# Expert gating of the first quarter moved to half-group token products, with the half-step semaphore numbering rebased

A Trainium2 kernel in raw Bass, reviewed for correctness before it was run.

## The reference

~~~python
import jax, jax.numpy as jnp
from jax import lax
import numpy as np
D_MODEL = 1024
BATCH = 1
SEQ = 128
DEPTH = 2
DEC_BATCH = 1
DEC_SEQ = 256
PAST_LEN = 128
GRID_W = 64
N_A_LAYERS = (DEPTH + 1) // 2
N_C_LAYERS = DEPTH // 2
MIX_W = D_MODEL
A_W = MIX_W // 2
HD_A = 64
H_A = A_W // HD_A
W_LORA = 64
A_LORA = 64
G_LORA = 128
A_COLS = 3 * A_W + 2 * W_LORA + 2 * A_LORA + G_LORA
B_W = MIX_W - A_W
H_B = 4
GD_B = B_W // H_B
CHUNK = 128
AB_COLS = A_COLS + 2 * B_W
CONV_W = 31
CONV_HALF = CONV_W // 2
N_KEYS = 128
N_EXPERTS = N_KEYS * N_KEYS
PEER_HEADS = 8
PEER_TOPK = 16
D_QUERY = 256
D_HALF = D_QUERY // 2
PEER_BLOCK = 128
EPS = 1e-6
LN_EPS = 1e-5
GN_EPS = 64e-5
kernel_name = 'hybrid_rwkv7_gmlp_conformer_peer_dit_step'
def _rmsnorm(x, g):
    xf = x.astype(jnp.float32)
    y = xf * lax.rsqrt(jnp.mean(xf * xf, axis=-1, keepdims=True) + EPS)
    return (y * g.astype(jnp.float32)).astype(x.dtype)
def _layernorm(x, g, b, eps=LN_EPS):
    xf = x.astype(jnp.float32)
    m = jnp.mean(xf, axis=-1, keepdims=True)
    v = jnp.mean(jnp.square(xf - m), axis=-1, keepdims=True)
    return ((xf - m) * lax.rsqrt(v + eps) * g.astype(jnp.float32) + b.astype(jnp.float32)).astype(x.dtype)
def _modulation(cvec, w, b):
    return (jax.nn.silu(cvec) @ w + b)[:, None, :]
def _centred_shift(z):
    zp = jnp.pad(z, ((0, 0), (1, 1), (0, 0)))
    return 0.5 * (zp[:, :-2] + zp[:, 2:])
def _wkv_scan(r, w, k, v, a, b, s0, reverse):
    def step(S, inp):
        rt, wt, kt, vt, at, bt = inp
        sa = jnp.einsum('nhij,nhj->nhi', S, at)
        S = S * wt[:, :, None, :] + sa[..., None] * bt[:, :, None, :] + vt[..., None] * kt[:, :, None, :]
        return S, jnp.einsum('nhij,nhj->nhi', S, rt)
    xs = tuple(jnp.moveaxis(t, 1, 0) for t in (r, w, k, v, a, b))
    s_fin, y = lax.scan(step, s0.astype(jnp.float32), xs, reverse=reverse)
    return s_fin, jnp.moveaxis(y, 0, 1)
def _rwkv7_bidir(za, s0, i, p):
    n, T, _ = za.shape
    za = za.astype(jnp.float32)
    za = za + p['mu_a'][i] * (_centred_shift(za) - za)
    sizes = [A_W, A_W, A_W, W_LORA, W_LORA, A_LORA, A_LORA]
    splits = [int(s) for s in np.cumsum(sizes)]
    r, k, v, wlo_f, wlo_b, alo_f, alo_b, glo = jnp.split(za, splits, axis=-1)
    hs = lambda t: t.reshape(n, T, H_A, HD_A)
    g = jax.nn.sigmoid(glo) @ p['g2'][i]
    kk = hs(k * p['k_k'][i])
    kk = kk / jnp.maximum(jnp.sqrt(jnp.sum(kk * kk, axis=-1, keepdims=True)), 1e-12)
    y_sum = 0.0
    bonus = 0.0
    finals = []
    for d, (wlo, alo, rev) in enumerate(((wlo_f, alo_f, False), (wlo_b, alo_b, True))):
        w_log = -jax.nn.softplus(-(p['w0'][i, d] + jnp.tanh(wlo) @ p['w2'][i, d])) - 0.5
        decay = jnp.exp(-jnp.exp(w_log))
        a = jax.nn.sigmoid(p['a0'][i, d] + alo @ p['a2'][i, d])
        kd = k * (1.0 + (a - 1.0) * p['k_a'][i])
        s_fin, y = _wkv_scan(hs(r), hs(decay), hs(kd), hs(v), -kk, kk * hs(a), s0[:, d], rev)
        y_sum = y_sum + y
        bonus = bonus + jnp.sum(hs(r * kd * p['r_k'][i]), axis=-1, keepdims=True) * hs(v)
        finals.append(s_fin)
    m = jnp.mean(y_sum, axis=-1, keepdims=True)
    var = jnp.mean(jnp.square(y_sum - m), axis=-1, keepdims=True)
    gn = ((y_sum - m) * lax.rsqrt(var + GN_EPS)).reshape(n, T, A_W) * p['lnx_g'][i] + p['lnx_b'][i]
    out = (gn + bonus.reshape(n, T, A_W)) * g
    return out, jnp.stack(finals, axis=1)
def _chunk_gmlp(u, vb, i, p):
    n, T, _ = u.shape
    vb = _layernorm(vb.reshape(n, T, H_B, GD_B), p['lnv_g'][i].reshape(H_B, GD_B), p['lnv_b'][i].reshape(H_B, GD_B))
    vb = vb.reshape(n, T // CHUNK, CHUNK, H_B, GD_B)
    sp = jnp.einsum('gpq,ncqgd->ncpgd', p['w_s'][i], vb) + p['b_s'][i].T[None, None, :, :, None]
    return u * sp.reshape(n, T, B_W)
def _mixer_ab(h, i, p, s0):
    z = h @ p['w_in_ab'][i]
    za = z[..., :A_COLS]
    u = z[..., A_COLS:A_COLS + B_W]
    vb = z[..., A_COLS + B_W:]
    ya, s_fin = _rwkv7_bidir(za, s0, i, p)
    yb = _chunk_gmlp(u, vb, i, p)
    y = jnp.concatenate([ya.astype(h.dtype), yb.astype(h.dtype)], axis=-1) @ p['w_out_ab'][i]
    return y, s_fin
def _conformer_conv(h, i, p, seg_len):
    n, T, D = h.shape
    z = h @ p['w_pw1'][i] + p['b_pw1'][i]
    z = z[..., :D] * jax.nn.sigmoid(z[..., D:])
    segs = T // seg_len
    zr = z.reshape(n * segs, seg_len, D)
    zr = lax.conv_general_dilated(zr, p['conv_k'][i][:, None, :].astype(zr.dtype), window_strides=(1,),
                                  padding=((CONV_HALF, CONV_HALF),), dimension_numbers=('NWC', 'WIO', 'NWC'),
                                  feature_group_count=D) + p['conv_b'][i]
    z = _layernorm(zr.reshape(n, T, D), p['lnc_g'][i], p['lnc_b'][i])
    return jax.nn.silu(z) @ p['w_pw2'][i] + p['b_pw2'][i]
def _peer(h, l, p):
    n, T, D = h.shape
    wq = p['w_query'][l]
    sk = p['sub_keys'][l].astype(jnp.float32)
    eu = p['expert_u'][l]
    ev = p['expert_v'][l]
    def block(xb):
        P = xb.shape[0]
        q = (xb @ wq).reshape(P, PEER_HEADS, 2, D_HALF).astype(jnp.float32)
        s = jnp.einsum('phcd,ckd->phck', q, sk)
        sv, si = lax.top_k(s, PEER_TOPK)
        cand = (sv[:, :, 0, :, None] + sv[:, :, 1, None, :]).reshape(P, PEER_HEADS, PEER_TOPK * PEER_TOPK)
        cidx = (si[:, :, 0, :, None] * N_KEYS + si[:, :, 1, None, :]).reshape(P, PEER_HEADS, PEER_TOPK * PEER_TOPK)
        fv, fi = lax.top_k(cand, PEER_TOPK)
        eidx = jnp.take_along_axis(cidx, fi, axis=-1)
        gate = jax.nn.softmax(fv, axis=-1)
        ue = eu[eidx]
        ve = ev[eidx]
        act = jax.nn.gelu(jnp.einsum('phkd,pd->phk', ue, xb).astype(jnp.float32), approximate=False)
        return jnp.einsum('phk,phkd->pd', (gate * act).astype(xb.dtype), ve)
    out = lax.map(block, h.reshape(-1, PEER_BLOCK, D))
    return out.reshape(n, T, D)
def _layer(x, mod, l, p, s0, seg_len):
    sh1, sc1, gt1, sh2, sc2, gt2 = jnp.split(mod.astype(x.dtype), 6, axis=-1)
    h = _rmsnorm(x, p['norm1'][l]) * (1 + sc1) + sh1
    s_fin = None
    if l % 2 == 0:
        y, s_fin = _mixer_ab(h, l // 2, p, s0)
    else:
        y = _conformer_conv(h, l // 2, p, seg_len)
    x = x + gt1 * y
    h = _rmsnorm(x, p['norm2'][l]) * (1 + sc2) + sh2
    x = x + gt2 * _peer(h, l, p)
    return x, s_fin
def setup_inputs(seed: int = 0) -> dict:
    key = jax.random.key(seed)
    ks = iter(jax.random.split(key, 64))
    f32 = jnp.float32
    def nrm(shape, scale):
        return jax.random.normal(next(ks), shape, f32) * scale
    def uni(shape, lo, hi):
        return jax.random.uniform(next(ks), shape, f32, lo, hi)
    D = D_MODEL
    return {
        'x_prompt': nrm((BATCH, SEQ, D), 1.0),
        'x_sample': nrm((DEC_BATCH, DEC_SEQ, D), 1.0),
        'state_rwkv': nrm((DEC_BATCH, N_A_LAYERS, 2, H_A, HD_A, HD_A), 0.5),
        'c': nrm((DEC_BATCH, D), 1.0),
        'c_ctx': nrm((D,), 1.0),
        'w_mod': nrm((DEPTH, D, 6 * D), 0.5 * D ** -0.5),
        'b_mod': nrm((DEPTH, 6 * D), 0.02),
        'norm1': 1.0 + nrm((DEPTH, D), 0.02),
        'norm2': 1.0 + nrm((DEPTH, D), 0.02),
        'norm_f': 1.0 + nrm((D,), 0.02),
        'w_in_ab': nrm((N_A_LAYERS, D, AB_COLS), D ** -0.5),
        'mu_a': uni((N_A_LAYERS, A_COLS), 0.0, 1.0),
        'w0': nrm((N_A_LAYERS, 2, A_W), 0.5),
        'w2': nrm((N_A_LAYERS, 2, W_LORA, A_W), 0.5 * W_LORA ** -0.5),
        'a0': nrm((N_A_LAYERS, 2, A_W), 0.3),
        'a2': nrm((N_A_LAYERS, 2, A_LORA, A_W), 0.5 * A_LORA ** -0.5),
        'g2': nrm((N_A_LAYERS, G_LORA, A_W), G_LORA ** -0.5),
        'k_k': 0.85 + nrm((N_A_LAYERS, A_W), 0.05),
        'k_a': 1.0 + nrm((N_A_LAYERS, A_W), 0.05),
        'r_k': nrm((N_A_LAYERS, A_W), 0.1),
        'lnx_g': 1.0 + nrm((N_A_LAYERS, A_W), 0.02),
        'lnx_b': nrm((N_A_LAYERS, A_W), 0.02),
        'lnv_g': 1.0 + nrm((N_A_LAYERS, B_W), 0.02),
        'lnv_b': nrm((N_A_LAYERS, B_W), 0.02),
        'w_s': nrm((N_A_LAYERS, H_B, CHUNK, CHUNK), CHUNK ** -0.5),
        'b_s': 1.0 + nrm((N_A_LAYERS, H_B, CHUNK), 0.1),
        'w_out_ab': nrm((N_A_LAYERS, MIX_W, D), MIX_W ** -0.5),
        'w_pw1': nrm((N_C_LAYERS, D, 2 * D), D ** -0.5),
        'b_pw1': nrm((N_C_LAYERS, 2 * D), 0.02),
        'conv_k': nrm((N_C_LAYERS, CONV_W, D), CONV_W ** -0.5),
        'conv_b': nrm((N_C_LAYERS, D), 0.02),
        'lnc_g': 1.0 + nrm((N_C_LAYERS, D), 0.02),
        'lnc_b': nrm((N_C_LAYERS, D), 0.02),
        'w_pw2': nrm((N_C_LAYERS, D, D), D ** -0.5),
        'b_pw2': nrm((N_C_LAYERS, D), 0.02),
        'w_query': nrm((DEPTH, D, PEER_HEADS * D_QUERY), D ** -0.5),
        'sub_keys': nrm((DEPTH, 2, N_KEYS, D_HALF), D_HALF ** -0.5),
        'expert_u': nrm((DEPTH, N_EXPERTS, D), D ** -0.5),
        'expert_v': nrm((DEPTH, N_EXPERTS, D), 0.5),
    }
def reference(x_prompt, x_sample, state_rwkv, c, c_ctx, w_mod, b_mod, norm1, norm2, norm_f,
              w_in_ab, mu_a, w0, w2, a0, a2, g2, k_k, k_a, r_k, lnx_g, lnx_b, lnv_g, lnv_b, w_s, b_s, w_out_ab,
              w_pw1, b_pw1, conv_k, conv_b, lnc_g, lnc_b, w_pw2, b_pw2,
              w_query, sub_keys, expert_u, expert_v):
    p = dict(norm1=norm1, norm2=norm2, w_in_ab=w_in_ab, mu_a=mu_a, w0=w0, w2=w2, a0=a0, a2=a2, g2=g2,
             k_k=k_k, k_a=k_a, r_k=r_k, lnx_g=lnx_g, lnx_b=lnx_b, lnv_g=lnv_g, lnv_b=lnv_b, w_s=w_s, b_s=b_s,
             w_out_ab=w_out_ab, w_pw1=w_pw1, b_pw1=b_pw1, conv_k=conv_k, conv_b=conv_b, lnc_g=lnc_g,
             lnc_b=lnc_b, w_pw2=w_pw2, b_pw2=b_pw2, w_query=w_query, sub_keys=sub_keys,
             expert_u=expert_u, expert_v=expert_v)
    xc = x_prompt
    n_ctx, ctx_len = x_prompt.shape[0], x_prompt.shape[1]
    zero_state = jnp.zeros((n_ctx, 2, H_A, HD_A, HD_A), jnp.float32)
    ctx_states = []
    for l in range(DEPTH):
        mod = _modulation(c_ctx[None, :], w_mod[l], b_mod[l])
        xc, s_fin = _layer(xc, mod, l, p, zero_state, ctx_len)
        if s_fin is not None:
            ctx_states.append(s_fin)
    y_prompt = _rmsnorm(xc, norm_f)
    new_state_rwkv = jnp.stack(ctx_states, axis=1).astype(x_prompt.dtype)
    rows = x_sample.shape[1] // GRID_W
    xs = x_sample
    for l in range(DEPTH):
        mod = _modulation(c, w_mod[l], b_mod[l])
        s0 = state_rwkv[:, l // 2] if l % 2 == 0 else None
        xs, _ = _layer(xs, mod, l, p, s0, x_sample.shape[1] // rows)
    y_sample = _rmsnorm(xs, norm_f)
    return (y_prompt, y_sample, new_state_rwkv)
_drawn_inputs = setup_inputs
def setup_inputs(seed=0):
    import zlib
    import numpy as np
    out = dict(_drawn_inputs(seed))
    spreads = {}
    factors = {'state_rwkv': 6.107,
     'norm2': 17.428,
     'norm_f': 23.387,
     'lnx_g': 80.566,
     'lnx_b': 87.957,
     'lnv_g': 36.368,
     'lnv_b': 35.715,
     'b_pw1': 8.0,
     'conv_b': 6.481,
     'lnc_g': 98.987,
     'lnc_b': 93.74,
     'b_pw2': 65.926,
     'b_s': 2.9,
     'r_k': 4.348}
    for name, (base, spread) in spreads.items():
        noise = np.random.default_rng([zlib.crc32(name.encode()), seed]).standard_normal(out[name].shape)
        drawn = base * np.exp(spread * noise) if base else spread * noise
        out[name] = __import__('jax').numpy.asarray(drawn.astype(out[name].dtype))
    for name, factor in factors.items():
        out[name] = (out[name] * factor).astype(out[name].dtype)
    return out
~~~

## The kernel before

This version passed the check below.

Parts that the change does not touch are left out, as marked.

~~~python
from contextlib import ExitStack
import numpy as np
import concourse.bass as bass
from concourse import mybir
P = 128
D = 1024
DC = D // P
T_CTX, T_LAT = 128, 256
T = T_CTX + T_LAT
GROUPS = ((0, T_CTX), (T_CTX, T))
A_W = 512
HEAD = 64
NP_ = A_W // P
A_CH = 15
IN_CH = 23
CHUNK = 64
NCH = T // CHUNK
TS = T + 1
LAT0 = T_CTX + 1
CONV_W, HALO = 31, 15
ROW = 64
NROW = T // ROW
ROWP = ROW + 2 * HALO
DVE_TAPS = 19
POOL_TAPS = CONV_W - DVE_TAPS
TAP_STEP, TAP_ROUND = 4, 4
NK = 128
RING = 4
SPLIT = 4
IN_SPLIT = 3
QT = 4
JQ = NK // QT
GRP = T // JQ
SEQ_TILES = 16 + NK * 2
POOL_TILES = 16 + JQ + SPLIT
ALU = mybir.AluOpType
ACT = mybir.ActivationFunctionType
AX = mybir.AxisListType.X
# ... lines 39 to 42 left out
GATE_UP = 2.0 ** 14
U32 = mybir.dt.uint32
EPS, LN_EPS, GN_EPS = 1e-6, 1e-5, 64e-5
DECAY = float(np.exp(-0.5))
LOWEST = -3.4e38
SMALL = [
# ... lines 49 to 52 left out
MIXER = [
# ... lines 54 to 65 left out
SM, NSMALL = offsets(SMALL)
MX, NMIXER = offsets(MIXER)
STREAM = [("mod%d" % _k, DC) for _k in range(6)] + [("in", IN_CH), ("mod6", DC), ("mod7", DC), ("mod8", DC),
# ... lines 69 to 75 left out
N_DENSE = POS["peer1"] - SEQ_TILES
T_Q0, T_PW1, T_Q1 = N_DENSE0, N_DENSE0 + 16, N_DENSE + 16
EARLY = 2
def dense(n):
    return n + 1 - (SEQ_TILES if n >= POS["pw1"] else 0)
START = [("q", j) for j in range(16)] + [("u", j) for j in range(JQ)]
N_START = len(START)
ROUTED = N_START - 3
PHASES = (
# ... lines 85 to 105 left out
SEG = ((0, 0, T_CTX), (T_CTX, LAT0, T_LAT))
SCAN = (
# ... lines 108 to 110 left out
MOD_COL = 448
PARTS = ((0, 0), (0, 1), (1, 0))
LEVELS = (2, 4, 8, 16, 32)
# ... lines 114 to 130 left out
RW_JOBS = []
for _d in range(2):
    RW_JOBS += [(_d,) + j for j in pair_jobs(_d)] + [(_d,) + j for j in scan_jobs(_d)]
RW_AT = {j[:3]: i for i, j in enumerate(RW_JOBS)}
RW_EV = []
# ... lines 136 to 139 left out
def build_trunk(nc, x_t, small_d, mixer_d, w_tiles, e_u, e_v, y_t, s_new):
    ctx = ExitStack()
    with ctx:
        def sb(name, cols, dt=F32):
            return ctx.enter_context(nc.sbuf_tensor(name, [P, cols], dt))
        def sem(name):
            return ctx.enter_context(nc.semaphore(name))
# ... lines 147 to 155 left out
        IN_AT = 20032
        MROW = 2 * D
        ARENA = 44096 - NMIXER - DC * T - 4
        with ExitStack() as mixers:
            h_sb = mixers.enter_context(nc.sbuf_tensor("h_sb", [P, DC * T + 4], F32))
            smallm = mixers.enter_context(nc.sbuf_tensor("smallm", [P, NMIXER], F32))
            arena = mixers.enter_context(nc.sbuf_tensor("arena", [P, ARENA], F32))
        with ExitStack() as parts:
            parts.enter_context(nc.sbuf_tensor("before_parts", [P, DC * T + 4 + NMIXER + IN_AT], F32))
            in_split = parts.enter_context(nc.sbuf_tensor("in_split", [P, IN_SPLIT * 2 * D], F32R))
            in_h = parts.enter_context(nc.sbuf_tensor("in_h", [P, 2 * DC * T], F32R))
# ... lines 167 to 175 left out
        gate_t = sb("gate_t", 4 * T, F16)
        hot_i = sb("hot_i", 2 * GRP * P, F16)
        hot_j = sb("hot_j", GRP * JQ, F16)
        hot_g = sb("hot_g", GRP * 2 * JQ, F16)
        gate_sum = sb("gate_sum", GRP // 2 * JQ)
        QW = JQ * T
        gated = sb("gated", 2 * QW)
        bank = [ctx.enter_context(nc.psum_tensor("bank%d" % i, [P, 512], F32)) for i in range(8)]
        def sm(name, a=0, b=None):
            buf, at = (small, SM) if name in SM else (smallm, MX)
            o, n = at[name]
            return buf[:, o + a:o + (n if b is None else b)]
        def ar(o, n):
            assert o + n <= ARENA, (o, n)
# ... lines 190 to 283 left out
        ZP = o
        zp = ar(o, A_CH * (TS + 2)).rearrange("p (c t) -> p c t", t=TS + 2)
        GM = ZP + A_CH * (TS + 2)
# ... lines 287 to 321 left out
        CO = DC * NROW * ROWP
# ... lines 323 to 331 left out
        def pairs(ap):
            return ap.rearrange("p t (c u) -> p t c u", u=2)
        oh_i = hot_i[:, :].rearrange("p (s t i) -> p s t i", s=2, i=P)
        oh_j = hot_j[:, :].rearrange("p (t j) -> p t j", j=JQ)
        oh_g = hot_g[:, :].rearrange("p (t y j) -> p t y j", t=GRP, y=2)
        routeT = routes_t[:, :].rearrange("p (k t u) -> p k t u", t=T, u=2)
        gateT = gate_t[:, :].rearrange("p (y t u) -> p y t u", t=T, u=2)
# ... lines 339 to 380 left out
        def _(sp):
            def put(n, src, free, count):
                if free is not None:
                    sp.wait_ge(free, count)
                sl = n % RING
                sp.dma_start(ring[:, sl * D:(sl + 1) * D], src).then_inc(w_land[sl], 16)
            def load(n, src):
                m = n - RING
                if m < 0:
                    put(n, src, None, 0)
                elif m < N_DENSE0:
                    put(n, src, dense_used, dense(m))
                elif m < POS["pw1"]:
                    put(n, src, lo_ready, m - N_DENSE0 + 1)
                elif m < POS["peer1"]:
                    put(n, src, dense_used, dense(m))
                else:
                    put(n, src, lo_ready, SEQ_TILES + m - POS["peer1"] + 1)
            def experts(l, wq):
# ... lines 400 to 403 left out
                for first, uq, vq, _ in PHASES:
                    kinds = [(e_u, uq)] * (uq is not None) + [(e_v, vq)] * (vq is not None)
                    steps = 4 // len(kinds)
                    with sp.Fori(0, JQ // steps) as it:
# ... lines 408 to 488 left out
        def _(act):
# ... lines 490 to 499 left out
            def round_tile(l, e, it=None):
                n = POS["peer%d" % l] + e
                r, p_ = n % RING, (SEQ_TILES * l + e) % SPLIT
                i = 0 if it is None else it
                act.wait_ge(w_land[r], val(i, 16, 16 * (n // RING + 1)))
                act.wait_ge(tile_used, val(i, 4, SEQ_TILES * l + e + 1))
# ... lines 506 to 513 left out
            def norm_act(l, which, ready=None, count=None):
# ... lines 515 to 517 left out
                for c in range(DC):
                    if ready is not None:
                        act.wait_ge(ready, count(c))
                    act.activation(sq3[:, c, :], x3[:, c, :], ACT.Square).then_inc(sq_ready, 1)
# ... lines 522 to 584 left out
            for d in range(2):
# ... lines 586 to 602 left out
                for j, (dd, name, g, e) in enumerate(RW_JOBS):
                    if dd != d or e != "A":
                        continue
                    act.wait_ge(rw_mm, j + 1)
                    ps = bank[j % 8]
                    if name == "VTOK":
                        dst = vtok[:, g * 512:(g + 1) * 512]
                    elif name == "BTOK":
                        dst = btok[:, g * 512:(g + 1) * 512]
                    elif name == "KTOK":
                        dst = ktok[:, g * 512:(g + 1) * 512]
                    elif name[0] == "F":
                        dst = fm[:, g * 512:(g + 1) * 512]
                    elif name[:2] == "TR":
                        dst = dm[:, g * 512:(g + 1) * 512]
                    elif name == "X":
                        dst = xs_[:, :]
                    else:
# ... lines 621 to 626 left out
            act.wait_ge(st_in, 5)
            act.activation(gq, gy, ACT.Square).then_inc(act_ready, 1)
            for p in range(4):
                act.wait_ge(st_mm, 12 + p + 1)
                act.activation(gmean[:, p, :], bank[4 + p][:, 0:TS], ACT.Sqrt, bias=epsb[:, 2:3]).then_inc(st_rt, 1)
            norm_act(0, 1, res_done, lambda c: c + 1)
            def peer_act(l):
                E0, U0, V0, M0 = SEQ_TILES * l, NK * l, NK * l, NK * l
                for e in range(EARLY, SPLIT):
                    round_tile(l, e)
                for e, (kind, j) in enumerate(START):
                    act.wait_ge(tile_used, E0 + e + 1 + SPLIT)
                    if kind == "q":
                        if j >= 2:
                            act.wait_ge(s_mm, 16 * l + j - 1)
                        act.activation(q_sb[:, j % 2, :], bank[j % 2][:, 0:T], ACT.Copy).then_inc(q_evac, 1)
                    else:
                        act.activation(buf4[:, 0, j, :], bank[6 + j % 2][:, 0:T], ACT.Gelu).then_inc(gelu_done, 1)
                    round_tile(l, e + SPLIT)
                    if 1 <= e <= 16:
                        scores(l, e - 1)
                    if e == N_START - 8:
                        act.wait_ge(cand_max, l + 1)
                        act.activation(ge, ge, ACT.Exp).then_inc(e_ready, 1)
                    if e == ROUTED:
                        for k in range(3):
                            act.wait_ge(route_t, 3 * l + k + 1)
                            act.activation(routeT[:, k] if k < 2 else gateT[:, 0],
                                           bank[2 + k][:, 0:T].unsqueeze(2).to_broadcast([P, T, 2]), ACT.Copy)\
                               .then_inc(route_e, 1)
                for first, uq, vq, gq_ in PHASES:
                    w = 2 if uq is not None and vq is not None else 1
                    steps = 4 // w
                    H0 = 2 * JQ * l + JQ * (vq or 0)
                    def coef_hi(i, s):
                        v = val(i, steps, V0 + vq * JQ + s)
                        sl = s % 2
                        act.activation(cp4[:, sl, 0, :],
                                       buf4[:, vq % 2, bass.ds(val(i, steps, s), 1), :].rearrange("p o t -> p (o t)"),
                                       ACT.Copy).then_inc(chi, 1)
                    def body(i, last):
                        for s in range(steps):
                            e = first + w * s
                            if uq is not None:
                                act.wait_ge(tile_used, val(i, 4, E0 + e + 1 + SPLIT))
                                if vq is not None:
                                    act.wait_ge(clo, val(i, steps, V0 + vq * JQ + s + 1))
                                round_tile(l, e + SPLIT, it=i)
                                ub = 6 if vq is not None else (6, 5)[s % 2]
                                act.activation(buf4[:, uq % 2, bass.ds(val(i, steps, s), 1), :]
                                               .rearrange("p o t -> p (o t)"), bank[ub][:, 0:T], ACT.Gelu)\
                                   .then_inc(gelu_done, 1)
                                e += 1
                            if vq is not None:
                                if not (last and s == steps - 1):
                                    coef_hi(i, s + 1)
                                if not (last and vq == QT - 1):
                                    act.wait_ge(tile_used, val(i, 4, E0 + e + 1 + SPLIT))
                                    round_tile(l, e + SPLIT, it=i)
                                else:
                                    act.wait_ge(tile_used, val(i, 4, E0 + e + 1 + SPLIT))
                    if vq is not None:
                        act.wait_ge(mult_done, M0 + (vq + 1) * JQ + 2)
                        coef_hi(0, 0)
                    n = JQ // steps
                    with act.Fori(0, n - 1) as it:
                        body(it, False)
# ... lines 694 to 746 left out
        def _(pe):
# ... lines 748 to 761 left out
            def linear(n, out, rhs, ready=None, before=0):
                landed(n)
                for c in range(DC):
                    if ready is not None:
                        pe.wait_ge(ready, before + c + 1)
                    mm = pe.matmul(out, wt(n, c), rhs[c], start=(c == 0), stop=(c == DC - 1))
# ... lines 768 to 846 left out
            for d in range(2):
# ... lines 848 to 864 left out
                for j, (dd, name, g, e) in enumerate(RW_JOBS):
# ... lines 866 to 876 left out
                    if name in ("X", "U", "S", "Y"):
                        s = g
                        for ci, (chain, c) in enumerate(SCAN[d][s]):
                            which = 0 if chain == "lat" else 1
                            g3, w0 = c // 2, (c % 2) * 4
                            for p in range(4):
# ... lines 883 to 885 left out
                                for hp in range(2):
# ... lines 887 to 892 left out
                                    if name == "X":
# ... lines 894 to 898 left out
                                        mm = pe.matmul(out, un(lak), un(vtok), start=False, stop=True)
                                    elif name == "U":
                                        if p == 0 and hp == 0 and ci == 0:
                                            pe.wait_ge(rw_evA, RW_EV[RW_AT[(d, "X", s)]][1])
                                        mm = pe.matmul(out, un(dT), xs_[hh, col:col + 64], start=True, stop=True)
                                    elif name == "S":
                                        if p == 0 and hp == 0 and ci == 0:
                                            pe.wait_ge(rw_evA, RW_EV[RW_AT[(d, "U", s)]][1])
# ... lines 907 to 927 left out
                    for w in range(8):
                        for hp in range(2):
                            out = ps[H(hp), w * 64:w * 64 + 64]
                            if name == "LT":
                                a, b = tok(bt_, w, hp), tok(at_, w, hp)
                            elif name == "LAK":
                                a, b = tok(kt_, w, hp), tok(at_, w, hp)
                            elif name == "MRB":
                                a, b = tok(bt_, w, hp), tok(rt_, w, hp)
                            elif name == "MRK":
                                a, b = tok(kt_, w, hp), tok(rt_, w, hp)
                            elif name == "VTOK":
                                a, b = zs[H(hp), 8 + w % 4, tcol(2 * g + w // 4):tcol(2 * g + w // 4) + 64], eye[H(hp)]
                            elif name == "BTOK":
                                a, b = tok(bt_, w, hp), eye[H(hp)]
                            elif name == "KTOK":
                                a, b = tok(kt_, w, hp), eye[H(hp)]
                            elif name == "D0":
                                a, b = unit(em, w, hp), eye[H(hp)]
                            elif name[0] == "F":
                                a, b = unit(em, w, hp), unit(dm, w, hp)
                            elif name[:2] == "GT":
                                a, b = unit(fm, w, hp), unit(dT, w, hp)
                            else:
# ... lines 952 to 987 left out
            def peer_pe(l):
# ... lines 989 to 1001 left out
                    if 16 * l + j >= 2:
                        pe.wait_ge(s_evac, 16 * l + j - 1)
                    for b in range(3):
                        mm = pe.matmul(bank[2 + j % 2][:, b * P:(b + 1) * P], q_sb[:, j % 2, b * P:(b + 1) * P],
                                       sm("sk", (2 * l + c) * P, (2 * l + c + 1) * P), start=True, stop=True)
                    mm.then_inc(s_mm, 1)
                for e, (kind, j) in enumerate(START):
                    pe.wait_ge(lo_ready, E0 + e + 1)
                    if e == 0:
                        for c in range(DC - 1):
                            pe.wait_ge(lo_h, DC * l + c + 1)
                            product(e, bank[0][:, 0:T], [c])
                        pe.wait_ge(lo_h, DC * l + DC)
                        product(e, bank[0][:, 0:T], [DC - 1]).then_inc(tile_used, 1)
                        continue
                    if kind == "q":
                        if j >= 2:
                            pe.wait_ge(q_evac, 16 * l + j - 1)
                        product(e, bank[j % 2][:, 0:T], range(DC)).then_inc(tile_used, 1)
                    else:
                        pe.wait_ge(gelu_done, U0 + j + 1)
                        product(e, bank[6 + j % 2][:, 0:T], range(DC)).then_inc(tile_used, 1)
                    if 1 <= e <= 16:
                        score(e - 1)
                    if e == ROUTED:
                        pe.wait_ge(route, 7 * l + 7)
                        for k in range(3):
                            for b in range(3):
                                mm = pe.transpose(bank[2 + k][:, b * P:(b + 1) * P], routes[:, k, b, :], sm("ident"))
                            mm.then_inc(route_t, 1)
                for first, uq, vq, gq_ in PHASES:
                    w = 2 if uq is not None and vq is not None else 1
                    steps = 4 // w
                    H0 = 2 * JQ * l + JQ * (vq or 0)
                    if vq == 0:
                        pe.wait_ge(gelu_done, U0 + 2 * JQ + 2)
                        pe.wait_ge(mult_done, M0 + JQ + 2)
                        for b in range(6):
                            pe.matmul(bank[b][:, :], nil[:, 0:P], nil.unsqueeze(1).to_broadcast([P, 2, 2 * P]),
                                      start=True, stop=True)
                    def tokens(i, s):
                        gb = 7 if (vq is not None) else (7, 4)[s % 2]
                        pe.wait_ge(mult_done, val(i, steps, M0 + gq_ * JQ + s + (2 if vq is not None else 1)))
                        pe.wait_ge(oh_ready, val(i, 2 * steps, 2 * (M0 + gq_ * JQ + s + 1)))
                        for x in range(GRP):
                            for y in range(2):
                                mm = pe.matmul(bank[gb][:, x * JQ:(x + 1) * JQ], oh_i[:, s % 2, x, :],
                                               oh_g[:, x, y, :], start=(y == 0), stop=(y == 1))
                        mm.then_inc(tok_mm, 1)
                    def half_tokens(i, s, h):
                        g = M0 + gq_ * JQ + s
                        if h == 0:
                            pe.wait_ge(mult_done, val(i, steps, g + 2))
                            pe.wait_ge(oh_ready, val(i, 2 * steps, 2 * (g + 1)))
                        else:
                            pe.wait_ge(half_done, val(i, steps, H0 + s + 1))
                        for x in range(GRP // 2):
                            o, t = x * 2 * JQ, h * GRP // 2 + x
                            mm = pe.matmul(bank[7][:, o:o + 2 * JQ], oh_i[:, s % 2, t, :],
                                           oh_g[:, t].rearrange("p y j -> p (y j)"), start=True, stop=True)
                        mm.then_inc(tok_mm if h else half_mm, 1)
                    def values(e, sl):
                        for b in range(3):
                            for hf in range(2):
                                for x, y in PARTS:
                                    mm = pe.matmul(bank[2 * b + hf][:, :], cp4[:, sl, x, b * P:(b + 1) * P],
                                                   part(e, y, hf * 512, (hf + 1) * 512), start=False, stop=True,
                                                   skip_group_check=True)
                        mm.then_inc(tile_used, 1)
                    def body(i):
                        for s in range(steps):
                            e = first + w * s
                            ub = 6 if vq is not None else (6, 5)[s % 2]
                            if uq is not None:
                                pe.wait_ge(lo_ready, val(i, 4, E0 + e + 1))
                                pe.wait_ge(gelu_done, val(i, steps, U0 + uq * JQ + s + (2 if vq is not None else 1)))
                                product(e, bank[ub][:, 0:T], range(DC)).then_inc(tile_used, 1)
                                if w == 2:
                                    half_tokens(i, s, 0)
                                e += 1
                            if vq is not None:
                                pe.wait_ge(lo_ready, val(i, 4, E0 + e + 1))
                                pe.wait_ge(clo, val(i, steps, V0 + vq * JQ + s + 1))
                                values(e, s % 2)
                            if w == 2:
                                half_tokens(i, s, 1)
                            elif gq_ is not None:
                                tokens(i, s)
                    if gq_ is not None:
                        pe.wait_ge(route_e, 3 * l + 3)
                    with pe.Fori(0, JQ // steps) as it:
                        body(it)
                pe.wait_ge(out_evac, 6 * l + 6)
                for c in range(DC):
                    if c >= 2:
                        pe.wait_ge(out_used, 16 * l + 2 * c - 2)
                    for b in range(3):
                        mm = pe.transpose(bank[6 + c % 2][:, b * P:(b + 1) * P], otok[:, b, c * P:(c + 1) * P],
                                          sm("ident"))
                    mm.then_inc(out_t, 1)
            peer_pe(0)
            norm_pe()
            def mean(c):
                pe.wait_ge(conv_done, c + 1)
                return pe.matmul(bank[4][:, 0:T], sm("mean_d"), acc[:, c, :], start=(c == 0), stop=(c == DC - 1))
            pe.wait_ge(out_used, 16)
            for m in range(8):
                for w in range(2):
                    if m >= 2:
                        pe.wait_ge(glu_done, m - 1)
                    linear(POS["pw1"] + 2 * m + w, bank[2 * (m % 2) + w][:, 0:T], hs,
                           h_ready if m == w == 0 else None, 2 * DC)
                if m >= 3:
                    mean(m - 3)
            pe.wait_ge(glu_done, 7)
            mod_rows(10)
            for c in range(DC - 3, DC):
                mm = mean(c)
# ... lines 1120 to 1137 left out
        def _(dve):
# ... lines 1139 to 1218 left out
            for d in range(2):
# ... lines 1220 to 1258 left out
                for j, (dd, name, g, e) in enumerate(RW_JOBS):
                    if dd != d or e != "V":
                        continue
                    dve.wait_ge(rw_mm, j + 1)
# ... lines 1263 to 1266 left out
                    if name == "LT":
                        dve.tensor_tensor(grp(ltm), ps3, strict, ALU.mult).then_inc(rw_evV, 1)
                        dve.wait_ge(rw_evV, RW_EV[j][1])
                        dve.tensor_tensor(grp(em), grp(ltm), band(0), ALU.mult).then_inc(lt_ready, 1)
                    elif name == "LAK":
                        dve.tensor_tensor(grp(lak), ps3, strict, ALU.mult).then_inc(rw_evV, 1)
                    elif name == "MRB":
                        dve.tensor_tensor(grp(mrb), ps3, incl, ALU.mult).then_inc(rw_evV, 1)
                    elif name == "MRK":
                        dve.tensor_tensor(grp(mrk), ps3, incl, ALU.mult).then_inc(rw_evV, 1)
                    elif name == "D0":
                        dve.wait_ge(lt_ready, 18 * d + g + 1)
                        st.mark(dve.tensor_tensor(grp(dm), ps3, eye, ALU.add))
                        dve.tensor_tensor(grp(dT), grp(em), eye, ALU.add).then_inc(rw_evV, 1)
                        dve.wait_ge(rw_evV, RW_EV[j][1])
                        dve.tensor_tensor(grp(em), grp(ltm), band(1), ALU.mult).then_inc(lt_ready, 1)
                    elif name[:2] == "GT":
                        lev = LEVELS.index(int(name[2:]))
                        dve.tensor_tensor(grp(dT), grp(dT), ps3, ALU.add).then_inc(rw_evV, 1)
                        if lev + 1 < len(LEVELS):
                            dve.tensor_tensor(grp(em), grp(ltm), band(lev + 2), ALU.mult).then_inc(lt_ready, 1)
                    elif name == "S":
                        s = g
                        n = len(SCAN[d][s])
# ... lines 1291 to 1346 left out
            def residual(l, gate, c, src, done):
                for g, (a, b) in enumerate(GROUPS):
                    ins = dve.scalar_tensor_tensor(x3[:, c, a:b], src[:, a:b], mod4[:, l, gate + c, g:g + 1],
                                                   x3[:, c, a:b], ALU.mult, ALU.add)
                    if done is not None:
                        ins.then_inc(done, 1)
                return ins
# ... lines 1354 to 1358 left out
            def top16(rows, vals, idxs, tmps, free=None):
# ... lines 1360 to 1366 left out
                for n, (v, t) in enumerate(zip(vals, tmps)):
                    ins = dve.max(v[:, 8:16], t)
                    if n == 0 and free is not None:
                        ins.then_inc(free, 1)
                        dve.wait_ge(free, free_n[0])
# ... lines 1372 to 1377 left out
            def peer_dve(l):
# ... lines 1379 to 1402 left out
                                            .to_broadcast([P, 3, P, 2])))
                st.settle()
                shape = [P, 8, 16, 16]
                pos = iota_h[:, 0:16].rearrange("p (a u) -> p a u", u=2).unsqueeze(1).to_broadcast([P, P, 8, 2])
                for b in range(3):
                    for oh, f in ((oh1, fa), (oh2, fb)):
                        st.mark(dve.tensor_tensor(oh.rearrange("p (n a u) -> p n a u", a=8, u=2), pos,
                                                  f[:, b].unsqueeze(2).to_broadcast([P, P, 8, 2]), ALU.is_equal))
                    st.settle()
                    for oh, c in ((oh1, 0), (oh2, 1)):
                        hka = oh.rearrange("p (h k a) -> p h k a", h=8, a=16)
                        st.mark(dve.tensor_tensor(hka, hka, sif5[:, b, :, c, :].unsqueeze(2).to_broadcast(shape),
                                                  ALU.mult))
                    st.settle()
                    for oh, c in ((oh1, 0), (oh2, 1)):
                        dve.tensor_reduce(routes[:, c, b].rearrange("p (h k) -> p h k", k=16),
                                          oh.rearrange("p (h k a) -> p h k a", h=8, a=16), AX, ALU.add)\
                           .then_inc(route, 1)
                    dve.wait_ge(route, 7 * l + 2 * b + 2)
                dve.wait_ge(e_ready, l + 1)
                st.link(dve.tensor_reduce(gsum, ge, AX, ALU.add))
                st.link(dve.reciprocal(gsum, gsum))
                dve.scalar_tensor_tensor(routes[:, 2].rearrange("p b (h k) -> p (b h) k", k=16),
                                         ge.rearrange("p b h k -> p (b h) k"), GATE_UP,
                                         gsum.rearrange("p b h k -> p (b h) k").to_broadcast([P, 24, 16]),
                                         ALU.mult, ALU.mult).then_inc(route, 1)
                dve.wait_ge(route_e, 3 * l + 3)
                st.link(dve.tensor_tensor(gate_rest, bank[4][:, 0:T], gateT[:, 0, :, 0], ALU.subtract))
                st.link(dve.tensor_copy(gateT[:, 1], gate_rest.unsqueeze(2).to_broadcast([P, T, 2])))
                E0, V0, M0, U0 = SEQ_TILES * l, NK * l, NK * l, NK * l
                for first, uq, vq, gq_ in PHASES:
                    w = 2 if uq is not None and vq is not None else 1
                    steps = 4 // w
                    H0 = 2 * JQ * l + JQ * (vq or 0)
                    n = JQ // steps
                    def hots(i, s):
                        g = M0 + gq_ * JQ + s
                        t = bass.ds(val(i, steps * GRP, s * GRP), GRP)
                        dve.wait_ge(tok_mm, val(i, steps, g + 1))
                        dve.tensor_tensor(pairs(oh_i[:, s % 2]), pairs(iota_h[:, :].unsqueeze(1).to_broadcast([P, GRP, P])),
                                          routeT[:, 0, t].unsqueeze(2).to_broadcast([P, GRP, P // 2, 2]), ALU.is_equal)\
                           .then_inc(oh_ready, 1)
                        dve.wait_ge(oh_ready, val(i, 2 * steps, 2 * g + 1))
                        dve.tensor_tensor(pairs(oh_j), pairs(iota_h[:, gq_ * JQ:(gq_ + 1) * JQ].unsqueeze(1)
                                                             .to_broadcast([P, GRP, JQ])),
                                          routeT[:, 1, t].unsqueeze(2).to_broadcast([P, GRP, JQ // 2, 2]),
                                          ALU.is_equal).then_inc(col_ready, 1)
                    def gated_cols(i, s):
                        t = bass.ds(val(i, steps * GRP, s * GRP), GRP)
                        dve.wait_ge(col_ready, val(i, steps, M0 + gq_ * JQ + s + 1))
                        for y in range(2):
                            op = dve.tensor_tensor(pairs(oh_g[:, :, y, :]), pairs(oh_j),
                                                   gateT[:, y, t].unsqueeze(2).to_broadcast([P, GRP, JQ // 2, 2]),
                                                   ALU.mult)
                        op.then_inc(oh_ready, 1)
                    def rest(i, e):
                        r, p_ = (POS["peer%d" % l] + e) % RING, (E0 + e) % SPLIT
                        dve.wait_ge(hi_ready, val(i, 4, E0 + e + 1))
                        dve.tensor_tensor(split[:, (2 * p_ + 1) * D:(2 * p_ + 2) * D], ring[:, r * D:(r + 1) * D],
                                          split[:, 2 * p_ * D:(2 * p_ + 1) * D].bitcast(F32), ALU.subtract)\
                           .then_inc(lo_ready, 1)
                    def coef_lo(i, s):
                        sl = s % 2
                        dve.wait_ge(chi, val(i, steps, V0 + vq * JQ + s + 1))
                        dve.tensor_tensor(cp4[:, sl, 1, :],
                                          buf4[:, vq % 2, bass.ds(val(i, steps, s), 1), :]
                                          .rearrange("p o t -> p (o t)"),
                                          cp4[:, sl, 0, :].bitcast(F32), ALU.subtract).then_inc(clo, 1)
                    def gate_half(i, s, h):
                        n = val(i, steps, H0 + s + 1)
                        if h == 0:
                            dve.wait_ge(half_mm, n)
                        else:
                            dve.wait_ge(tok_mm, val(i, steps, M0 + gq_ * JQ + s + 3))
                        cols = bank[7][:, 0:GRP * JQ].rearrange("p (t y j) -> p j t y", y=2, j=JQ)
                        total = gate_sum[:, :].rearrange("p (j t) -> p j t", j=JQ)
                        dst = buf4[:, gq_ % 2, :, bass.ds(val(i, steps * GRP, s * GRP + h * GRP // 2), GRP // 2)]
                        dve.tensor_reduce(total, cols, AX, ALU.add).then_inc(sum_ready, 1)
                        dve.wait_ge(sum_ready, val(i, 2 * steps, 2 * H0 + 2 * s + h + 1))
                        dve.scalar_tensor_tensor(dst, total, 1.0 / GATE_UP, dst, ALU.mult, ALU.mult)\
                           .then_inc(mult_done if h else half_done, 1)
                    def body(i, last):
                        for s in range(steps):
                            end = last and s == steps - 1
                            e = first + w * s + SPLIT
                            if gq_ is not None and not end:
                                hots(i, s + 1)
                            if vq is not None and not end:
                                coef_lo(i, s + 1)
                            if w == 2:
                                gate_half(i, s, 0)
                                rest(i, e)
                                gate_half(i, s, 1)
                                if not end:
                                    gated_cols(i, s + 1)
                                rest(i, e + 1)
                                continue
                            if gq_ is not None:
                                gb = 7 if (vq is not None) else (7, 4)[s % 2]
                                dve.wait_ge(tok_mm, val(i, steps, M0 + gq_ * JQ + s + 3))
                                dst = buf4[:, gq_ % 2, :, bass.ds(val(i, steps * GRP, s * GRP), GRP)]
                                dve.scalar_tensor_tensor(dst, bank[gb][:, 0:JQ * GRP]
                                                         .rearrange("p (t j) -> p j t", j=JQ), 1.0 / GATE_UP,
                                                         dst, ALU.mult, ALU.mult).then_inc(mult_done, 1)
                                if not end:
                                    gated_cols(i, s + 1)
                            if not (last and vq == QT - 1):
                                rest(i, e)
                    if vq is not None:
                        coef_lo(0, 0)
                    if gq_ is not None:
                        dve.wait_ge(gelu_done, U0 + (gq_ + 1) * JQ + 2)
                        hots(0, 0)
                        gated_cols(0, 0)
                    if first == N_START:
                        dve.wait_ge(lo_ready, E0 + POOL_TILES)
                    with dve.Fori(0, n - 1) as it:
                        body(it, False)
                    body(n - 1, True)
                for c in range(DC):
                    dve.wait_ge(out_t, 8 * l + c + 1)
                    residual(l, 40, c, bank[6 + c % 2], out_used)
            peer_dve(0)
            dve.wait_ge(out_used, 16)
            norm_dve(1, 0)
            dve.wait_ge(pool_init, 7)
            def conv(m, i, t):
                out = row((acc, accs)[t % 2], m)
                dve.wait_ge(conv_tap, val(i, TAP_ROUND, m * DVE_TAPS + t - 1))
                dve.scalar_tensor_tensor(out, zc[:, m, :, bass.ds(val(i, TAP_ROUND, t), ROW)],
                                         small[:, bass.ds(val(i, DC * TAP_ROUND, SM["conv_k"][0] + DC * t + m), 1)],
# ... lines 1534 to 1576 left out
def _constants():
# ... lines 1578 to 1584 left out
    c["iota"] = np.tile(np.arange(P), (P, 1))
# ... lines 1586 to 1601 left out
    c["keep"] = np.tile(keep.reshape(1, -1), (P, 1))
# ... lines 1603 to 1610 left out
def kernel(**inputs):
# ... lines 1612 to 1651 left out
    ap = {k: nc.dram_tensor("in_" + k, v.shape, F32, kind="ExternalInput").ap() for k, v in arrays.items()}
    y_t = nc.dram_tensor("y_t", (D, T), F32, kind="ExternalOutput").ap()
    s_new = nc.dram_tensor("s_new", (2, NP_, P, HEAD), F32, kind="ExternalOutput").ap()
# ... lines 1655 to 1661 left out
~~~

## The change

The first gating phase (`vq is None`) used one accumulating pair of matmuls per token in `tokens`. The change gives it the path of the merged phases: one 64-column matmul per token covers both gate parts, and the Vector engine sums them with `tensor_reduce` before the multiply. Banks 4 and 7 are free in that phase, so the two halves get a bank each and the tensor engine need not wait between them. `H0` is rebased to three half-phases per layer so that every count stays continuous.

~~~diff
--- before.py
+++ after.py
@@ -656,9 +656,9 @@
                                .then_inc(route_e, 1)
                 for first, uq, vq, gq_ in PHASES:
                     w = 2 if uq is not None and vq is not None else 1
                     steps = 4 // w
-                    H0 = 2 * JQ * l + JQ * (vq or 0)
+                    H0 = 3 * JQ * l + JQ * (gq_ or 0)
                     def coef_hi(i, s):
                         v = val(i, steps, V0 + vq * JQ + s)
                         sl = s % 2
                         act.activation(cp4[:, sl, 0, :],
@@ -1031,9 +1031,9 @@
                             mm.then_inc(route_t, 1)
                 for first, uq, vq, gq_ in PHASES:
                     w = 2 if uq is not None and vq is not None else 1
                     steps = 4 // w
-                    H0 = 2 * JQ * l + JQ * (vq or 0)
+                    H0 = 3 * JQ * l + JQ * (gq_ or 0)
                     if vq == 0:
                         pe.wait_ge(gelu_done, U0 + 2 * JQ + 2)
                         pe.wait_ge(mult_done, M0 + JQ + 2)
                         for b in range(6):
@@ -1049,16 +1049,17 @@
                                                oh_g[:, x, y, :], start=(y == 0), stop=(y == 1))
                         mm.then_inc(tok_mm, 1)
                     def half_tokens(i, s, h):
                         g = M0 + gq_ * JQ + s
+                        hb = (7, 4)[h] if vq is None else 7
                         if h == 0:
                             pe.wait_ge(mult_done, val(i, steps, g + 2))
                             pe.wait_ge(oh_ready, val(i, 2 * steps, 2 * (g + 1)))
-                        else:
+                        elif vq is not None:
                             pe.wait_ge(half_done, val(i, steps, H0 + s + 1))
                         for x in range(GRP // 2):
                             o, t = x * 2 * JQ, h * GRP // 2 + x
-                            mm = pe.matmul(bank[7][:, o:o + 2 * JQ], oh_i[:, s % 2, t, :],
+                            mm = pe.matmul(bank[hb][:, o:o + 2 * JQ], oh_i[:, s % 2, t, :],
                                            oh_g[:, t].rearrange("p y j -> p (y j)"), start=True, stop=True)
                         mm.then_inc(tok_mm if h else half_mm, 1)
                     def values(e, sl):
                         for b in range(3):
@@ -1082,9 +1083,11 @@
                             if vq is not None:
                                 pe.wait_ge(lo_ready, val(i, 4, E0 + e + 1))
                                 pe.wait_ge(clo, val(i, steps, V0 + vq * JQ + s + 1))
                                 values(e, s % 2)
-                            if w == 2:
+                            if w == 2 or vq is None:
+                                if w == 1:
+                                    half_tokens(i, s, 0)
                                 half_tokens(i, s, 1)
                             elif gq_ is not None:
                                 tokens(i, s)
                     if gq_ is not None:
@@ -1432,9 +1435,9 @@
                 E0, V0, M0, U0 = SEQ_TILES * l, NK * l, NK * l, NK * l
                 for first, uq, vq, gq_ in PHASES:
                     w = 2 if uq is not None and vq is not None else 1
                     steps = 4 // w
-                    H0 = 2 * JQ * l + JQ * (vq or 0)
+                    H0 = 3 * JQ * l + JQ * (gq_ or 0)
                     n = JQ // steps
                     def hots(i, s):
                         g = M0 + gq_ * JQ + s
                         t = bass.ds(val(i, steps * GRP, s * GRP), GRP)
@@ -1473,9 +1476,9 @@
                         if h == 0:
                             dve.wait_ge(half_mm, n)
                         else:
                             dve.wait_ge(tok_mm, val(i, steps, M0 + gq_ * JQ + s + 3))
-                        cols = bank[7][:, 0:GRP * JQ].rearrange("p (t y j) -> p j t y", y=2, j=JQ)
+                        cols = bank[(7, 4)[h] if vq is None else 7][:, 0:GRP * JQ].rearrange("p (t y j) -> p j t y", y=2, j=JQ)
                         total = gate_sum[:, :].rearrange("p (j t) -> p j t", j=JQ)
                         dst = buf4[:, gq_ % 2, :, bass.ds(val(i, steps * GRP, s * GRP + h * GRP // 2), GRP // 2)]
                         dve.tensor_reduce(total, cols, AX, ALU.add).then_inc(sum_ready, 1)
                         dve.wait_ge(sum_ready, val(i, 2 * steps, 2 * H0 + 2 * s + h + 1))
@@ -1496,9 +1499,14 @@
                                 if not end:
                                     gated_cols(i, s + 1)
                                 rest(i, e + 1)
                                 continue
-                            if gq_ is not None:
+                            if vq is None:
+                                gate_half(i, s, 0)
+                                gate_half(i, s, 1)
+                                if not end:
+                                    gated_cols(i, s + 1)
+                            elif gq_ is not None:
                                 gb = 7 if (vq is not None) else (7, 4)[s % 2]
                                 dve.wait_ge(tok_mm, val(i, steps, M0 + gq_ * JQ + s + 3))
                                 dst = buf4[:, gq_ % 2, :, bass.ds(val(i, steps * GRP, s * GRP), GRP)]
                                 dve.scalar_tensor_tensor(dst, bank[gb][:, 0:JQ * GRP]
~~~

## The check

The check is the build for the chip, then a run in the instruction-level simulator with its race detector on. The run must end, and the outputs must be finite and agree with the reference within bounds. The ways it can end:

A. it passes
B. a data race: two accesses to the same memory (SBUF, PSUM or DRAM) that nothing orders, a PSUM bank conflict among them
C. a semaphore race: a wait that different increments can meet, or an increment or clear that is not ordered with a wait and can change what the wait sees
D. deadlock or hang: instructions wait on each other for ever, whether the build finds the cycle, the simulator stops, or the run times out
E. NaN or inf turns up in an output or on the way
F. wrong values: finite, but they differ from the reference by more than the check allows
G. a read of memory that was never written or still holds another tile's data, or an access out of bounds
H. the build refuses the kernel: no space, an operand or instruction that the hardware rules do not allow, or a check of the builder such as low-precision accumulation
I. the chip stops the program with an error

## The review, before the run

`PHASES` is not shown. The tile arithmetic (48 + 32 + 64 + 64 + 32 + 32 = 272) implies (uq, vq, gq) = (1,–,0), (2,0,1), (3,1,2), (–,2,3), (–,3,–). JQ = 32 and GRP = 12. Only the first phase has `vq is None`, with `w = 1`, `steps = 4` and 8 trips.

**Counts.** `half_mm`, `half_done` and half of `sum_ready` now advance 32 per phase for gq 0, 1 and 2, which is 96 per layer. `H0 = 3 * JQ * l + JQ * (gq_ or 0)` gives 0, 32, 64 and then 96 for layer 1. The waits for `sum_ready` at `2 * H0 + 2 * s + h + 1` match. In the first phase nobody waits on `half_done`. It reaches 32, and the next phase's first wait is for 33. `tok_mm` and `mult_done` still advance once per step. Safe.

**Bank 7 and bank 4.** The h = 0 product waits for `mult_done` at `g + 2`, so with the two starting credits all earlier steps are finished. That frees both banks, because the h = 1 multiply follows both reduces. The first use of bank 7 follows the last start GELU through DVE's `gelu_done` wait and `oh_ready`. The first use of bank 4 follows `route_e` and, through `oh_ready`, the `gate_rest` read. The zeroing of banks 0–5 waits for `mult_done >= M0 + JQ + 2`. Products use banks 6 and 5. Safe.

**oh_i, oh_j, oh_g.** `gated_cols(i, s + 1)` still follows the `tok_mm` wait inside `gate_half(i, s, 1)`. `hots` is unchanged. Safe.

**Progress.** PE at step k waits for DVE's step k−1, which needs only PE's step k−1 products. `rest` runs four tiles ahead. No cycle.

**Shapes and numerics.** Six tokens × 64 columns = 384 columns, inside a bank. `p (t y j) -> p j t y` gives t = 6, and the destination columns are `s*12 + h*6`. This is the arithmetic the merged phases already use.

**gate_sum: least trust.** There is one copy, and both halves use it. `gate_half(0)` runs reduce → `gate_sum`, waits for `sum_ready`, then a `scalar_tensor_tensor` reads `total` and increments `half_done`. `gate_half(1)` then writes `total` again with `tensor_reduce`.

In the merged phases this overwrite is ordered through PE. The h = 1 product waits for `half_done`, so DVE's `tok_mm` wait before the second reduce proves that the first multiply has finished. The `sum_ready` wait does not prove it, because it covers only the reduce before that multiply.

The change makes the PE wait conditional, `elif vq is not None:`. In the first phase PE issues both halves back to back, so `tok_mm` can be posted before the first multiply even starts. The two calls are now adjacent on DVE, and nothing orders the multiply's read of `gate_sum` before the second reduce's write. The bank split removed the PSUM reason for the wait, but the same wait also protected the SBUF scratch. The next step's h = 0 reduce is ordered, through `mult_done` and `half_mm`.

Both accesses are on one in-order engine, so the question is whether the detector demands a semaphore for write-after-read there. The kernel waits in exactly such places:
- In `D0`, `rw_evV` is waited for between reading `em` into `dT` and rewriting `em`.
- In the route loop, `dve.wait_ge(route, 7 * l + 2 * b + 2)` comes before `oh1` and `oh2` are rewritten.
- In `hots`, `oh_ready` is waited for before `oh_j` is rewritten.

None of these is needed for a read-after-write. In `GT`, where DVE has no outstanding read of `em`, there is no such wait. The visible code holds no unguarded case of this kind. The remaining doubt is that those waits may be mere caution.

The repair is a DVE wait on `half_done` at `H0 + s + 1` before the second reduce, or two `gate_sum` buffers.

A 0.21, B 0.71, C 0.02, D 0.02, E 0.005, F 0.02, G 0.005, H 0.01, I 0.0

Forecast: B

## The result

The version failed with a data race.

~~~text
RaceCondition: Single-core race (core 0)
WRITE(gate_sum) without proper synchronization with prior op READ(gate_sum) which is DVE instruction #752, but this WRITE is only synchronized with DVE instructions through #751.
Prior Instruction I-14871 : DVE TensorScalarPtr out=[dt.float32@gated_set:R[DVE_tmp_14869][[24576, 128], [384, 32], [1, 6]]] in=[dt.float32@gate_sum_set:[[192, 128], [1, 192]], 0.00006103515625, dt.float32@gated_set:R[DVE_tmp_14869][[24576, 128], [384, 32], [1, 6]]] op0=AluOpType.mult reverse0=False op1=AluOpType.mult reverse1=False apply_transpose=False is_tensor_scalar_addr=False is_scalar_tensor_tensor=True is_tensor_tensor_scan=False negate_second_output=False  update:S[half_group_gated]++1
Current Instruction I-14875 : DVE TensorReduce wait:S[token_gate_product]>=R[DVE_tmp_14872] out=[dt.float32@gate_sum_set:[[192, 128], [1, 192]]] in=[dt.float32@bank4_set:[[512, 128], [1, 32], [64, 6], [32, 2]]] op=AluOpType.add axis=AxisListType.X  update:S[gate_sum_ready]++1
~~~

## The repair

A later version passed the same check. Against the failing version:

~~~diff
--- before.py
+++ after.py
@@ -171,19 +171,19 @@
         h_parts = sb("h_parts", 2 * DC * T, F32R)
         hp4 = h_parts[:, :].rearrange("p (x c t) -> p x c t", x=2, t=T)
         coef_parts = sb("coef_parts", 2 * 2 * T, F32R)
         cp4 = coef_parts[:, :].rearrange("p (s x t) -> p s x t", s=2, t=T)
         routes_t = sb("routes_t", 4 * T, F16)
         gate_t = sb("gate_t", 4 * T, F16)
         hot_i = sb("hot_i", 2 * GRP * P, F16)
         hot_j = sb("hot_j", GRP * JQ, F16)
         hot_g = sb("hot_g", GRP * 2 * JQ, F16)
-        gate_sum = sb("gate_sum", GRP // 2 * JQ)
+        gate_sum = sb("gate_sum", GRP * JQ)
         QW = JQ * T
         gated = sb("gated", 2 * QW)
         bank = [ctx.enter_context(nc.psum_tensor("bank%d" % i, [P, 512], F32)) for i in range(8)]
         def sm(name, a=0, b=None):
             buf, at = (small, SM) if name in SM else (smallm, MX)
             o, n = at[name]
             return buf[:, o + a:o + (n if b is None else b)]
         def ar(o, n):
             assert o + n <= ARENA, (o, n)
@@ -1472,19 +1472,19 @@
                                           .rearrange("p o t -> p (o t)"),
                                           cp4[:, sl, 0, :].bitcast(F32), ALU.subtract).then_inc(clo, 1)
                     def gate_half(i, s, h):
                         n = val(i, steps, H0 + s + 1)
                         if h == 0:
                             dve.wait_ge(half_mm, n)
                         else:
                             dve.wait_ge(tok_mm, val(i, steps, M0 + gq_ * JQ + s + 3))
                         cols = bank[(7, 4)[h] if vq is None else 7][:, 0:GRP * JQ].rearrange("p (t y j) -> p j t y", y=2, j=JQ)
-                        total = gate_sum[:, :].rearrange("p (j t) -> p j t", j=JQ)
+                        total = gate_sum[:, h * GRP // 2 * JQ:(h + 1) * GRP // 2 * JQ].rearrange("p (j t) -> p j t", j=JQ)
                         dst = buf4[:, gq_ % 2, :, bass.ds(val(i, steps * GRP, s * GRP + h * GRP // 2), GRP // 2)]
                         dve.tensor_reduce(total, cols, AX, ALU.add).then_inc(sum_ready, 1)
                         dve.wait_ge(sum_ready, val(i, 2 * steps, 2 * H0 + 2 * s + h + 1))
                         dve.scalar_tensor_tensor(dst, total, 1.0 / GATE_UP, dst, ALU.mult, ALU.mult)\
                            .then_inc(mult_done if h else half_done, 1)
                     def body(i, last):
                         for s in range(steps):
                             end = last and s == steps - 1
                             e = first + w * s + SPLIT
~~~

## Which parts matter

Each of these was run through the same check:

- only the part of the repair at lines 180 to 180 (from `gate_sum = sb("gate_sum", GRP // 2 * JQ)`) of the failing version: was refused by the build ("AssertionError: tensor_reduce output free size mismatch: expected 192 elements per partition for axis=X, but output has 384 elements. Input shape: (128, 32, 6, 2), output shape: (128, 32, 12) /   line 1533, in _: peer_dve(0) /   line 1528, in peer_dve: body(it, False)")
- only the part of the repair at lines 1481 to 1481 (from `total = gate_sum[:, :].rearrange("p (j t) -> p j t", j=JQ)`) of the failing version: was refused by the build ("IndexError: slice (Some(192), Some(384), None) for dimension 1 is out of range [0, 192] for [128, 192] /   line 1533, in _: peer_dve(0) /   line 1528, in peer_dve: body(it, False)")

## Why

**The fault.** `gate_half` runs twice per step on the Vector engine, and in the failing version both calls use the same scratch, `gate_sum[:, :]`. After its wait for PE, each call does three things:
- A `tensor_reduce` writes `total`.
- A wait on `sum_ready` covers that reduce.
- A `scalar_tensor_tensor` reads `total` and increments `half_done` (h = 0) or `mult_done` (h = 1).

The h = 1 reduce therefore overwrites the bytes that the h = 0 multiply has just read. The `sum_ready` wait cannot order that pair. It asks for `2 * H0 + 2 * s + h + 1`, which with h = 0 is the count reached by the first reduce, the instruction before the multiply.

Before the change only the merged phases used `gate_half`, and there the order came through the tensor engine. `half_tokens(i, s, 1)` waited for `half_done` at `H0 + s + 1` before its matmuls. When DVE then waited for `tok_mm`, that count proved that the h = 0 multiply had finished.

The change sends the phase with `vq is None` through `gate_half` and makes the wait conditional: `elif vq is not None:`. In that phase PE issues the h = 0 and h = 1 products back to back. What PE waited for there is `mult_done` at `g + 2` and `oh_ready` at `2 * (g + 1)`. These cover the multiplies of earlier steps and the one-hot tables of this step, but not this step's h = 0 multiply. Giving the halves banks 7 and 4 removed the conflict over PSUM, while `gate_sum` in SBUF stayed single.

**The message.** The prior READ is a `TensorScalarPtr` on `gate_sum_set` that updates `half_group_gated`. That is the h = 0 multiply. The current WRITE is a `TensorReduce` from `bank4_set` that waits on `token_gate_product`. Bank 4 is read by `gate_half` only for h = 1 with `vq is None`. Its output `[1, 192]` is the whole of the old `gate_sum` (6 tokens × 32 columns). The words "only synchronized with DVE instructions through #751" leave out the multiply, #752. #751 fits the h = 0 reduce that the `sum_ready` wait covers.

**The repair.** Two lines work together:
- `gate_sum = sb("gate_sum", GRP * JQ)` doubles the scratch from 192 to 384 columns.
- The new `total` takes columns 0–191 for h = 0 and 192–383 for h = 1.

The h = 1 reduce no longer touches the bytes that the h = 0 multiply reads. Each slot is next written one step later. By then DVE has waited for `half_mm` or `tok_mm` from PE work that followed `mult_done` at that step's `g + 2`, so both multiplies of the earlier step are done. This is a cure: the unordered overlap is gone, and in the first phase PE still issues both halves without a wait between them.

Neither line stands alone. The wider buffer alone was refused because the reduce output has 384 elements where 192 are expected. The slice alone was refused because 192–384 lies outside `[0, 192]`. Both stopped at the build, so neither run says anything about the race by itself. The repair leaves the bank choice and the `H0` numbering as they were, and the later version passed with them, so they were not the cause.

A DVE wait on `half_done` at `H0 + s + 1` before the h = 1 reduce, with one buffer, should also restore the order (not run). The reported pair belongs to the first trip of the phase with `vq is None`. The order is missing in every step of that phase.

## On a chip

Nothing shown settles whether a chip would be harmed. The skill page "VectorE: DVE Perf Modes" reports stale data for a same-engine read after a write with no semaphore, but gives no measurement of a write after a read, which is the case here. If the second reduce did land early, the multiply would take sums of the wrong half, with no error.

## The review in hindsight

The forecast and the cause were both right. The deciding step was to ask what the removed PE wait had protected besides PSUM: "the same wait also protected the SBUF scratch." The review then saw that "The `sum_ready` wait does not prove it, because it covers only the reduce before that multiply", which is the boundary between #751 and #752 in the message.

Both accesses are on one in-order engine, so it also had to judge whether such a pair counts as a race. It argued that, with a stated doubt, from the kernel's own habits: the waits in `D0`, in the route loop and in `hots` before scratch is rewritten. Of the two remedies it named, "two `gate_sum` buffers" is the one that the later version used and that passed.

No real flaw stands out. The phase list was rebuilt from tile counts, and the bank 4 operand in the message agrees with its first entry.

## What to carry to other kernels

When a wait is removed because its buffer has been doubled, list every other buffer that the same wait ordered, scratch in SBUF included. A cross-engine round trip may be the only thing that orders two instructions of one engine. Here the simulator refused a write after a read on the Vector engine where the waits covered only the instruction before the reader; check for a semaphore path that covers the reader itself. If scratch is doubled to remove the overlap, change the allocation and the slices together, since each alone was refused by the build here.
